# A change to a kernel

A Trainium2 kernel in raw Bass for eight cores. Each change is traced through the code before it is run; then its result is given, and at the end why.

## The inputs

From the reference program:

~~~python
D_MODEL = 1024
BATCH = 1
SEQ = 512
DEPTH = 2
N_HEADS = 16
D_NOPE = 64
D_V = 64
D_CQ = 256
D_CKV = 128
IDX_HEADS = 8
IDX_DIM = 64
TOPK_MAX = 256
Q_BLOCK = 128
W_IN_COLS = D_CQ + D_CKV + IDX_DIM + IDX_HEADS
CONV_WIDTH = 31
D_FF = 4 * D_MODEL
NUM_BUCKETS = 32
MAX_EXACT = 16
MAX_DISTANCE = 128
EPS = 1e-6
N_ATTN_LAYERS = (DEPTH + 1) // 2
N_CONV_LAYERS = DEPTH // 2
kernel_name = "dsa_conformer_interleaved_hybrid"
_drawn_inputs = setup_inputs
def setup_inputs(seed: int = 0) -> dict:
    key = jax.random.key(seed)
    ks = iter(jax.random.split(key, 32))
    nrm = lambda shape, scale: jax.random.normal(next(ks), shape, jnp.float32) * scale
    gain = lambda shape: 1.0 + 0.05 * jax.random.normal(next(ks), shape, jnp.float32)
    nA, nB, D = N_ATTN_LAYERS, N_CONV_LAYERS, D_MODEL
    return {
        "x": nrm((BATCH, SEQ, D), 1.0),
        "norm_mix": gain((DEPTH, D)),
        "norm_mlp": gain((DEPTH, D)),
        "norm_final": gain((D,)),
        "rel_bias": nrm((NUM_BUCKETS, N_HEADS), 0.5),
        "attn_w_in": nrm((nA, D, W_IN_COLS), D ** -0.5),
        "attn_q_norm": gain((nA, D_CQ)),
        "attn_kv_norm": gain((nA, D_CKV)),
        "attn_kidx_norm": gain((nA, IDX_DIM)),
        "attn_w_qidx": nrm((nA, D_CQ, IDX_HEADS * IDX_DIM), D_CQ ** -0.5),
        "attn_w_uq": nrm((nA, D_CQ, N_HEADS * D_NOPE), D_CQ ** -0.5),
        "attn_w_uk": nrm((nA, D_CKV, N_HEADS, D_NOPE), D_CKV ** -0.5),
        "attn_w_uv": nrm((nA, D_CKV, N_HEADS, D_V), D_CKV ** -0.5),
        "attn_w_o": nrm((nA, N_HEADS * D_V, D), (N_HEADS * D_V) ** -0.5),
        "conv_w_pw1": nrm((nB, D, 2 * D), D ** -0.5),
        "conv_b_pw1": nrm((nB, 2 * D), 0.02),
        "conv_w_dw": nrm((nB, CONV_WIDTH, D), CONV_WIDTH ** -0.5),
        "conv_b_dw": nrm((nB, D), 0.02),
        "conv_ln_g": gain((nB, D)),
        "conv_ln_b": nrm((nB, D), 0.02),
        "conv_w_pw2": nrm((nB, D, D), D ** -0.5),
        "conv_b_pw2": nrm((nB, D), 0.02),
        "mlp_w_up": nrm((DEPTH, D, D_FF), D ** -0.5),
        "mlp_w_down": nrm((DEPTH, D_FF, D), D_FF ** -0.5),
    }
def setup_inputs(seed=0):
    import zlib
    import numpy as np
    out = dict(_drawn_inputs(seed))
    spreads = {}
    factors = {'attn_kv_norm': 3.133,
     'conv_b_pw1': 6.557,
     'conv_b_dw': 3.889,
     'conv_ln_b': 7.811,
     'conv_b_pw2': 4.455,
     'conv_ln_g': 3.833}
    for name, (base, spread) in spreads.items():
        noise = np.random.default_rng([zlib.crc32(name.encode()), seed]).standard_normal(out[name].shape)
        drawn = base * np.exp(spread * noise) if base else spread * noise
        out[name] = __import__('jax').numpy.asarray(drawn.astype(out[name].dtype))
    for name, factor in factors.items():
        out[name] = (out[name] * factor).astype(out[name].dtype)
    return out
~~~

## The kernel

This version passes the check below. Parts that the changes do not touch are left out, as marked.

~~~python
from contextlib import ExitStack
import concourse.bass as bass
from concourse import mybir
from concourse.alu_op_type import AluOpType as ALU
F32 = mybir.dt.float32
ACT = mybir.ActivationFunctionType
AXIS = mybir.AxisListType
CORES = 8
P = 128
SEQ, D, D_FF = 512, 1024, 4096
KT = D // P
HEADS, D_HEAD = 16, 64
# ... lines 13 to 21 left out
OWN = SEQ // CORES
HALO = 32
ROWS = OWN + HALO
KB = SEQ // P
NEAR = SEQ - ROWS - MAX_DISTANCE
BAND = SEQ - NEAR
REV = ROWS - 1 + BAND
# ... lines 29 to 47 stand in the diff
BATCH = 4
TAP_GROUPS, FIRST_SUMMED = 4, 2
SCALAR_BATCHES = ((1, 3, 5, 7), (1, 3, 5, 7), (1, 3), (1, 3, 7))
VECTOR_BATCHES = (((0,), (2,), (4,), (6,)), ((0,), (2,), (4,), (6,)), ((0, 2), (4, 6), (5, 7)), ((0, 2), (4, 5, 6)))
SUM_ORDER = {2: ("v0", "s0", "v1", "s1", "v2"), 3: ("s0", "v0", "s1", "s2", "v1")}
SCALAR_DONE = [sum(len(b) for b in SCALAR_BATCHES[:g]) for g in range(TAP_GROUPS)]
# ... lines 54 to 56 left out
TAP_STEPS = 11
# ... lines 58 to 60 left out
def program(nc, keys_t, own_t, own_x, causal, vectors, w_in, rel_bias, buckets, w_qidx, w_uq, w_uk, w_uv, b_pw1,
# ... lines 62 to 64 left out
    with ctx:
        def sb(name, shape, dt=F32):
            return ctx.enter_context(nc.sbuf_tensor(name, shape, dt))
        def sem(name):
            return ctx.enter_context(nc.semaphore(name))
        ring = sb("ring", [P, RING, CHUNK])
        attn_b = sb("attn_b", [P, 4096])
        sa = sb("sa", [P, 4096])
        sc = sb("sc", [P, 5120])
        x = sb("x", [ROWS, D])
# ... lines 75 to 81 stand in the diff
            return ap.rearrange("p (k n) -> p k n", n=n)
        attn_a = ring[:, EARLY:RING, :].rearrange("p c n -> p (c n)")
        band = tiles(attn_a[0:ROWS, 0:HEADS * BAND], BAND)
        ckv = tiles(attn_a[:, 3584:4096], P)
        lg = tiles(attn_a[0:ROWS, 4096:4096 + HEADS * SEQ], SEQ)
# ... lines 87 to 94 left out
        relu_s = tiles(sa[0:ROWS, 2624:3648], SEQ)
        score = sc[0:ROWS, 0:512]
        pT, oT, o = tiles(sc[:, 1536:2304], KB * ROWS), tiles(sc[:, 3840:4608], ROWS), tiles(sc[0:ROWS, 512:768], P)
        caus = sc[0:ROWS, 4608:5120]
        sqk, ssum = tiles(sc[:, 0:1024], SEQ), sc[:, 1024:1536]
# ... lines 100 to 108 stand in the diff
        act_taps, tap_sums, dve_taps = ([attn_b[:, 512 * i:512 * i + 512].rearrange("p (m j n) -> p m j n", m=2, n=OWN)
                                         for i in r] for r in (range(4), range(4, 6), range(6, 8)))
        extra_taps = sc[:, 1792:2304].rearrange("p (m j n) -> p m j n", m=2, n=OWN)
# ... lines 112 to 121 stand in the diff
        wsc = small[0:ROWS, 40:48]
        m8 = small[0:ROWS, 48:56]
        rmax, nmax, sums, rsum = (small[0:ROWS, 56 + 16 * i:72 + 16 * i] for i in range(4))
        ms, rr = [small[0:ROWS, 120 + i:121 + i] for i in range(4)], [small[0:ROWS, 124 + i:125 + i] for i in range(4)]
        ms3 = [small[0:OWN, 222 + i:223 + i] for i in range(2)]
        mean = small[:, 128:192]
        inv, root, step = (sc[:, 1536 + OWN * i:1536 + OWN * i + OWN] for i in range(3))
# ... lines 129 to 150 stand in the diff
        x_in = [sem(f"x_in{i}") for i in range(len(X_PARTS))]
        ring_in = [sem(f"ring_in{i}") for i in range(RING)]
        def col(v, k=0):
            return vec[:, v + k:v + k + 1]
        def at(c):
# ... lines 156 to 163 stand in the diff
            return ps[:, 4 + g, :].rearrange("p (m j n) -> p m j n", m=2, n=OWN)
        def in_batch(b):
            return min(BATCH, TAPS - BATCH * b)
        def slot_free(sp, c):
            if c >= RING:
                sp.wait_ge(used, c - RING + 1)
# ... lines 170 to 178 left out
        def _(sp):
            sp.dma_start(vec[:, :], vectors).then_inc(vec_in, 16)
            for i, (first, end) in enumerate(X_PARTS):
                sp.dma_start(xkT[:, first:end, :], keys_t[:, first:end, :]).then_inc(x_in[i], 16)
                sp.dma_start(win[:, first:end, :], w_in[:, first:end, :]).then_inc(x_in[i], 16)
# ... lines 184 to 191 left out
            sp.wait_ge(rev_rdy, 1)
# ... lines 193 to 196 left out
            for c in range(CHUNKS):
                slot_free(sp, c)
                sp.dma_start(at(c), weights[c]).then_inc(ring_in[c % RING], 16)
                if c == C_MLP0 + 12:
                    sp.wait_ge(x_rdy, 2)
                    sp.dma_start(bp1.rearrange("p k n -> p (k n)"), b_pw1.to_broadcast([ROWS, 2 * D])).then_inc(bias_in, 16)
                    sp.dma_start(bp2, b_pw2.to_broadcast([OWN, D])).then_inc(bias_in, 16)
                    sp.dma_start(nfin, norm_final.to_broadcast([OWN, D])).then_inc(nfin_in, 16)
            sp.wait_ge(y_rdy, 2)
            sp.dma_start(out, y).then_inc(out_done, 16)
            sp.wait_ge(out_done, 16)
        @block.gpsimd
        def _(pool):
            pool.memset(ident[:, :], 0.0).then_inc(const_rdy, 1)
            pool.memset(ones[:, :], 1.0).then_inc(const_rdy, 1)
            pool.wait_ge(const_rdy, 2)
# ... lines 213 to 235 left out
        def _(act):
# ... lines 237 to 272 left out
            act.activation(ckvT, ps[:, 6, :], ACT.Copy, scale=col(V_KVN)).then_inc(kT_rdy, 1)
            act.wait_ge(qi_mm, 1)
            act.activation(qiT.rearrange("p k n -> p (k n)"), ps[:, 4, 0:4 * ROWS], ACT.Copy).then_inc(qi_rdy, 1)
# ... lines 276 to 279 left out
            for h in range(IDX_HEADS):
# ... lines 281 to 283 left out
                act.activation(relu_s[:, h % 2, :], ps[0:ROWS, 3 + h % 2, :], ACT.Relu).then_inc(sc_relu, 1)
            queries(0)
            queries(1)
            def take_values(*parts):
                for n in parts:
                    act.wait_ge(val_mm, n + 1)
                    act.activation(val[:, n // 2, 512 * (n % 2):512 * (n % 2) + 512], ps[:, 3 - n % 2, :],
                                   ACT.Copy).then_inc(val_rdy, 1)
            take_values(0, 1)
            latents = qlT.rearrange("p (g m e) n -> p g e m n", m=4, e=2)
            for n in range(4):
                act.wait_ge(ql_mm, n + 1)
                act.activation(latents[:, n % 2, n // 2], tiles(ps[:, (1, 4, 5, 0)[n], 0:4 * ROWS], ROWS),
                               ACT.Copy).then_inc(ql_rdy, 1)
            take_values(2, 3)
            load_table(ACT.Exp)
            for h in range(HEADS):
# ... lines 301 to 303 left out
                act.activation(lg[:, h, :], ps[0:ROWS, 6 + h % 2, :], ACT.Copy).then_inc(lg_rdy, 1)
            for t in range(HEADS + 5):
# ... lines 306 to 310 left out
                if 0 <= h < HEADS:
# ... lines 312 to 314 left out
                    act.activation(pT[:, h % 2, :], ps[:, h % 2, 0:KB * ROWS], ACT.Copy).then_inc(pt_rdy, 1)
                if t % 2 == 0 and t >= 6:
                    pair = (t - 6) // 2
                    act.wait_ge(ot_mm, pair + 1)
                    act.activation(oT[:, pair, :], ps[:, 4 + pair % 2, 0:ROWS], ACT.Copy).then_inc(ot_rdy, 1)
            def norm_stat(n, rows):
                act.wait_ge(x_rdy, 2 * n + 2)
# ... lines 322 to 363 stand in the diff
                act.wait_ge(ag_rdy, g + 1)
                act.activation(ag[:, g % 2, 256:512], ag[:, g % 2, 256:512], ACT.Sigmoid).then_inc(sig_rdy, 1)
            def multiply_taps(g, number):
                b = SCALAR_BATCHES[g][number]
                if g > FIRST_SUMMED:
                    if number < len(SCALAR_BATCHES[g - 1]):
                        act.wait_ge(batch_summed, summed(g - 1, f"s{number}"))
                elif g:
                    act.wait_ge(tap, tap_added(g - 1, number))
                for m in range(2):
                    for i in range(BATCH * b, BATCH * b + in_batch(b)):
                        w = col(V_DW, TAPS * (2 * g + m) + i)
                        first = number == i - BATCH * b == 0
# ... lines 377 to 380 left out
            def take_gated(g):
                act.wait_ge(ut_mm, g + 1)
                half = tiles(ps[:, 2 + g % 2, 0:2 * ROWS], ROWS)
                two = slice(2 * g, 2 * g + 2)
                act.activation(uT[:, two, 0:OWN], half[:, :, 0:OWN], ACT.Copy).then_inc(ut_rdy, 1)
                act.activation(uT[:, two, OWN:ROWS], half[:, :, OWN:ROWS], ACT.Copy, scale=col(V_HALO)).then_inc(ut_rdy, 1)
            take_gated(0)
            for g in range(4):
                act.wait_ge(ut_rdy, 2 * g + 2)
# ... lines 390 to 395 left out
            for half in range(2):
                t = slice(HALF * OWN * half, HALF * OWN * (half + 1))
                act.wait_ge(dev_rdy, half + 1)
                act.activation(dsq[:, t], dev[:, t], ACT.Square, scale=D ** -0.5).then_inc(dsq_rdy, 1)
# ... lines 400 to 402 left out
            for k in range(KT):
                t = slice(OWN * k, OWN * k + OWN)
                act.wait_ge(z_rdy, k // HALF + 1)
                act.activation(sz[:, t], z[:, t], ACT.Silu, scale=col(V_LNG, k), bias=col(V_LNB, k)).then_inc(silu_rdy, 1)
# ... lines 407 to 409 left out
            for half in range(2):
                t = slice(512 * half, 512 * half + 512)
                act.wait_ge(x_rdy, 7 + half)
                act.activation(last_squares[:, half, :], x[0:OWN, t], ACT.Square, scale=D ** -0.5,
                               accum_out=ms3[half]).then_inc(ss_rdy, 1)
            square_root(root10[0:OWN, 0:1], inv10[0:OWN, 0:1])
            act.wait_ge(rr_rdy, 4)
            act.activation(y[:, 512:1024], y[:, 512:1024], ACT.Copy, scale=rr[3][0:OWN, :]).then_inc(y_rdy, 1)
        @block.vector
        def _(dve):
            links = [0]
            def link(ins):
                links[0] += 1
                ins.then_inc(chain, 1)
                dve.wait_ge(chain, links[0])
            roots = [0]
            def inverse_root(dst, v, i, y, t):
# ... lines 427 to 432 left out
                return dve.tensor_tensor(dst, y, t, ALU.mult)
            def row_inverse_root(dst, mean_square, rows):
                v = v10[0:rows, 0:1]
                link(dve.tensor_scalar(v, mean_square, EPS, None, ALU.add))
                return inverse_root(dst, v, inv10[0:rows, 0:1], root10[0:rows, 0:1], step10[0:rows, 0:1])
# ... lines 438 to 448 stand in the diff
                dve.tensor_scalar(win[:, k, :], win[:, k, :], col(V_MIX0, k), None, ALU.mult).then_inc(win_rdy, 1)
            dve.wait_ge(own_stat, 1)
            dve.wait_ge(ones_rdy, 3)
            dve.tensor_scalar(v10[0:ROWS, 9:10], sso, EPS, None, ALU.add)
            dve.tensor_scalar(v5[0:ROWS, 4:5], sso, EPS, None, ALU.add)
            dve.wait_ge(ss_mm, 1)
            link(dve.tensor_scalar(v5[:, 0:4], ps[:, 5, 0:4], EPS, None, ALU.add))
            dve.wait_ge(stat_rdy, 2 * KB)
            dve.wait_ge(own_stat, 2)
# ... lines 458 to 466 left out
            dve.wait_ge(rev_mm, 1)
            dve.tensor_copy(revs, ps[0:HEADS, 7, 0:REV]).then_inc(rev_rdy, 1)
            dve.wait_ge(cqT_mm, 1)
            for n in range(2):
                dve.tensor_scalar(cqT[:, n, :], ps[:, 5, 128 * n:128 * n + ROWS], col(V_QN, n), None, ALU.mult).then_inc(
                    cqT_rdy, 1)
            for b in range(KB):
                dve.wait_ge(ckv_rdy, b + 1)
                dve.tensor_scalar(tiles(kid[:, b, :], IDX_DIM), ps[:, b, D_CKV:KV_COLS].unsqueeze(1).to_broadcast([P, 2, IDX_DIM]),
                                  r10[:, 4 + b:5 + b], None, ALU.mult).then_inc(kid_rdy, 1)
            dve.wait_ge(kT_mm, 2)
            dve.tensor_scalar(kidT, ps[:, 7, :], col(V_KIN), None, ALU.mult).then_inc(kT_rdy, 1)
            dve.wait_ge(caus_in, 16)
            dve.wait_ge(cq_rdy, 2)
            for h in range(IDX_HEADS):
# ... lines 482 to 484 left out
                dve.scalar_tensor_tensor(score, relu_s[:, h % 2, :], wsc[:, h:h + 1], score if h else caus, ALU.mult,
                                         ALU.add).then_inc(sc_acc, 1)
# ... lines 487 to 492 left out
            dve.tensor_scalar(score, score, TAKEN, MASKED, ALU.not_equal, ALU.mult).then_inc(mask_rdy, 1)
            dve.wait_ge(mask_rdy, 1)
            dve.tensor_tensor(score, score, caus, ALU.add).then_inc(mask_rdy, 1)
            dve.wait_ge(mask_rdy, 2)
            for t in range(HEADS + 4):
                if t < HEADS:
# ... lines 499 to 502 left out
                    dve.tensor_scalar(nmax[:, t:t + 1], rmax[:, t:t + 1], -1.0, None, ALU.mult).then_inc(nm_rdy, 1)
                if t % 2 == 1 and t >= 5:
                    pair = (t - 5) // 2
                    two = slice(2 * pair, 2 * pair + 2)
                    dve.wait_ge(ex_rdy, 2 * pair + 2)
                    dve.reciprocal(rsum[:, two], sums[:, two]).then_inc(rc_rdy, 1)
                    dve.wait_ge(rc_rdy, pair + 1)
                    dve.wait_ge(pv_mm, 2 * pair + 2)
                    if pair >= 2:
# ... lines 512 to 521 stand in the diff
                    four = slice(4 * half, 4 * half + 4)
                    dve.tensor_tensor(dst[:, four, :], tiles(ps[:, 2 + half, 0:4 * rows], rows),
# ... lines 524 to 557 stand in the diff
            dve.wait_ge(rr_rdy, 2)
            dve.wait_ge(bias_in, 32)
            def gates(g):
                dve.wait_ge(used, C_PW1 + 2 * g + 2)
                if g >= 2:
                    dve.wait_ge(u_rdy, g - 1)
                dve.scalar_tensor_tensor(ag[:, g % 2, :], ps[0:ROWS, g % 2, :], rr[1], bp1[:, g, :], ALU.mult,
                                         ALU.add).then_inc(ag_rdy, 1)
# ... lines 566 to 571 left out
            def convolve(g):
                sums, first = tap_sums[g % 2], TAP_STEPS * g
                def multiply(number, dst):
                    dve.tensor_tensor(dst, *windows(g, VECTOR_BATCHES[g][number][0]), ALU.mult).then_inc(tap, 1)
                def add(products, after):
                    dve.wait_ge(tap, first + after)
                    n = products.shape[2]
                    dve.tensor_tensor(sums[:, :, 0:n, :], sums[:, :, 0:n, :], products, ALU.add).then_inc(tap, 1)
# ... lines 580 to 582 left out
                dve.wait_ge(ut_rdy, 2 * g + 2)
# ... lines 584 to 588 left out
                dve.wait_ge(tap, first + 5)
# ... lines 590 to 596 left out
                dve.wait_ge(tap, first + TAP_STEPS)
                dve.tensor_reduce(tiles(conv, OWN)[:, 2 * g:2 * g + 2, :], sums.rearrange("p m j n -> p m n j"), AXIS.X,
                                  ALU.add).then_inc(conv_rdy, 1)
            def take_sums(g):
                dve.wait_ge(batch_summed, summed(g, SUM_ORDER[g][-1]))
                dve.tensor_reduce(tiles(conv, OWN)[:, 2 * g:2 * g + 2, :], batch_sums(g).rearrange("p m j n -> p m n j"), AXIS.X,
                                  ALU.add).then_inc(conv_rdy, 1)
            def multiply_for_sums(g):
                dve.wait_ge(ut_rdy, 2 * g + 2)
# ... lines 606 to 632 left out
            dve.wait_ge(mean_mm, 1)
            link(dve.tensor_scalar(mean, ps[:, 4, 0:OWN], 1.0 / D, None, ALU.mult))
            for half in range(2):
                t = slice(HALF * OWN * half, HALF * OWN * (half + 1))
                dve.tensor_tensor(tiles(dev[:, t], OWN), tiles(conv[:, t], OWN), over(mean, HALF), ALU.subtract).then_inc(
                    dev_rdy, 1)
            dve.wait_ge(var_mm, 1)
            link(dve.tensor_reduce(variance, ps[:, 5, 0:HALF * OWN].rearrange("p (k n) -> p n k", n=OWN), AXIS.X, ALU.add))
            link(dve.tensor_scalar(variance, variance, EPS, None, ALU.add))
            link(inverse_root(rstd, variance, inv, root, step))
            for half in range(2):
                t = slice(HALF * OWN * half, HALF * OWN * (half + 1))
# ... lines 645 to 666 stand in the diff
                t = slice(512 * half, 512 * half + 512)
                dve.wait_ge(x_rdy, 7 + half)
                last = dve.tensor_tensor(y[:, t], x[0:OWN, t], nfin[:, t], ALU.mult)
            link(last)
            dve.wait_ge(ss_rdy, 5)
            link(dve.tensor_tensor(ms3[0], ms3[0], ms3[1], ALU.add))
            row_inverse_root(rr[3][0:OWN, :], ms3[0], OWN).then_inc(rr_rdy, 1)
            dve.wait_ge(rr_rdy, 4)
            dve.tensor_scalar(y[:, 0:512], y[:, 0:512], rr[3][0:OWN, :], None, ALU.mult).then_inc(y_rdy, 1)
        @block.tensor
        def _(pe):
# ... lines 678 to 680 left out
            pe.wait_ge(const_rdy, 3)
            keep_clock("first inputs", 6)
            for k in range(KT + 1):
                if k < KT:
                    pe.wait_ge(win_rdy, k + 1)
                    for b in range(KB):
                        last = pe.matmul(ps[:, b, 0:KV_COLS], xkT[:, k, P * b:P * b + P], win[:, k, 0:KV_COLS], start=k == 0,
                                         stop=k == KT - 1)
                        if k == KT - 1:
                            last.then_inc(kv_mm, 1)
# ... lines 691 to 695 left out
            last.then_inc(own_mm, 1)
            pe.wait_ge(rel_in, 32)
            pe.matmul(ps[0:HEADS, 7, 0:REV], relb, onehot, start=True, stop=True).then_inc(rev_mm, 1)
            pe.wait_ge(ssum_add, KT)
            for b in range(KB):
                last = pe.matmul(ps[:, 5, b:b + 1], ssum[:, P * b:P * b + P], ones[:, 0:1], start=True, stop=True)
            last.then_inc(ss_mm, 1)
# ... lines 703 to 708 left out
            pe.wait_ge(ckv_rdy, KB)
# ... lines 710 to 765 left out
            def values(h):
                pair, e = h // 2, h % 2
                pe.wait_ge(pt_rdy, h + 1)
                if e == 0 and pair >= 2:
                    pe.wait_ge(o_rdy, pair - 1)
                for k in range(KB):
# ... lines 772 to 787 stand in the diff
                if t == 2:
                    keep_clock("first probabilities", 5)
                if t < HEADS:
                    pe.wait_ge(ex_rdy, t + 1)
                    if t >= 2:
# ... lines 793 to 799 left out
                if t % 2 == 0 and 4 <= t < HEADS + 4:
                    pair = (t - 4) // 2
                    pe.wait_ge(o_rdy, pair + 1)
                    if pair >= 2:
                        pe.wait_ge(ot_rdy, pair - 1)
                    pe.transpose(ps[:, 4 + pair % 2, 0:ROWS], o[:, pair % 2, :], ident[0:ROWS, 0:ROWS]).then_inc(ot_mm, 1)
                if t % 2 == 0 and t >= 6:
                    out_product((t - 6) // 2)
            def transposed_rows(n, rows):
                for half in range(2):
                    pe.wait_ge(x_rdy, 2 * n + half + 1)
                    for t in range(4):
                        k = 4 * half + t
# ... lines 813 to 869 stand in the diff
                for j in range(GROUPS):
                    if j + 2 < GROUPS:
                        up(j + 2)
                    if j + 1 < GROUPS:
                        by_feature(j + 1)
# ... lines 875 to 886 stand in the diff
                if g >= 2:
                    pe.wait_ge(ut_rdy, 2 * g - 2)
                for t in range(2):
                    last = pe.transpose(ps[:, 2 + g % 2, ROWS * t:ROWS * t + ROWS], u[:, g % 2, P * t:P * t + P],
                                        ident[0:ROWS, 0:ROWS])
                last.then_inc(ut_mm, 1)
# ... lines 893 to 898 left out
            for g in range(4):
                if g >= 2:
                    pe.wait_ge(ag_rdy, g - 1)
                for part in range(2):
                    c = C_PW1 + 2 * g + part
                    if g == 0:
                        pe.wait_ge(xg_rdy, 3 + part)
# ... lines 906 to 912 left out
                    last.then_inc(used, 1)
            def sum_batch(g, name):
# ... lines 915 to 921 left out
                first, last = (summed(g, SUM_ORDER[g][i]) for i in (0, -1))
# ... lines 923 to 933 left out
            mean_sums(3).then_inc(mean_mm, 1)
            keep_clock("deviations", 0)
            for half in range(2):
                pe.wait_ge(dsq_rdy, half + 1)
                last = pe.matmul(ps[:, 5, 0:HALF * OWN], ones[:, :], dsq[:, HALF * OWN * half:HALF * OWN * (half + 1)],
# ... lines 939 to 949 stand in the diff
def kernel(**inputs):
    import math as _math
    import numpy as _np
    import concourse.bacc as _bacc
    from concourse import mybir as _mybir
    from concourse.bass_utils import run_bass_kernel_spmd as _run
    a = {name: _np.asarray(v) for name, v in inputs.items()}
    def by_partition(w):
        return _np.ascontiguousarray(w.reshape(-1, P, w.shape[-1]).transpose(1, 0, 2))
# ... lines 959 to 971 stand in the diff
        return order
    pw1 = a["conv_w_pw1"][0].reshape(D, 2, 4, 256).transpose(2, 0, 1, 3).reshape(4, D, 512)
# ... lines 974 to 980 stand in the diff
    c_q, c_kv, k_idx, w_idx = _np.split(w_in, [D_CQ, D_CQ + D_CKV, D_CQ + D_CKV + IDX_DIM], axis=1)
    vectors = [cols(a["norm_mix"][0]), cols(a["norm_mlp"][0]), cols(a["norm_mix"][1]), cols(a["norm_mlp"][1]),
               cols(a["attn_q_norm"][0]), cols(a["conv_b_dw"][0]), cols(a["conv_ln_g"][0]), cols(a["conv_ln_b"][0]),
               a["conv_w_dw"][0][::-1].T.reshape(KT, P, TAPS).transpose(1, 0, 2).reshape(P, KT * TAPS),
               cols(a["attn_kv_norm"][0]), _np.concatenate([a["attn_kidx_norm"][0]] * 2)[:, None]]
# ... lines 986 to 1000 left out
    xs = a["x"][0]
    rows, slots = _np.arange(ROWS), _np.arange(SEQ)
    maps = []
    for core in range(CORES):
# ... lines 1005 to 1007 left out
        own = _np.ascontiguousarray(keys[::-1][:ROWS])
        token = newest - SEQ + 1 + slots
        visible = (slots[None, :] <= SEQ - 1 - rows[:, None]) & (token[None, :] >= 0)
        halo = _np.full((P, 1), 1.0 if core else 0.0, _np.float32)
# ... lines 1012 to 1022 left out
~~~

## The check

Each version is built for the chip and then run in the instruction-level simulator with its race detector on. The run must end, and the outputs must be finite and agree with the reference within bounds. A version can fail by a data race, a semaphore race, a deadlock, NaN or inf, wrong values, a read of memory that it has not written, or a refusal by the build. The simulator fills memory that was never written with NaN and refuses most reads of bytes that still belong to an earlier tile.

## Change 1, to the kernel above

~~~diff
--- before.py
+++ after.py
@@ -29,19 +29,19 @@
 X_PARTS = ((0, 1), (1, 2), (2, 4), (4, 6), (6, 8))
 X_PART = tuple(i for i, (first, end) in enumerate(X_PARTS) for _ in range(first, end))
 CHUNK = 2048
-FF = 512
+FF = 1024
 GROUPS = D_FF // FF
 C_WO, C_MLP0 = 0, 4
-C_PW1 = C_MLP0 + 4 * GROUPS
+C_PW1 = C_MLP0 + 8 * GROUPS
 C_PW2 = C_PW1 + 8
 C_MLP1 = C_PW2 + 4
-CHUNKS = C_MLP1 + 4 * GROUPS
+CHUNKS = C_MLP1 + 8 * GROUPS
 RING, EARLY = 18, 10
 def mlp_chunk(layer, kind, j):
     first = (C_MLP0, C_MLP1)[layer]
     if kind == "up":
-        return first + (2 * j if j < 2 else 4 * j - 4)
-    return first + min(4 * j + 6, 4 * GROUPS - 2 * (GROUPS - j))
+        return first + (4 * j if j < 2 else 8 * j - 8)
+    return first + min(8 * j + 12, 8 * GROUPS - 4 * (GROUPS - j))
 V_MIX0, V_MLP0, V_MIX1, V_MLP1, V_QN, V_BDW, V_LNG, V_LNB, V_DW = 0, 8, 16, 24, 32, 34, 42, 50, 58
 V_KVN = V_DW + KT * TAPS
 V_KIN, V_HALO, V_ALL = V_KVN + 1, V_KVN + 2, V_KVN + 3
@@ -75,7 +75,6 @@
         vec = sb("vec", [P, V_ALL])
         ident = sb("ident", [P, P])
         ones = sb("ones", [P, P])
-        fold_own, fold_halo = sb("fold_own", [P, OWN]), sb("fold_halo", [P, OWN])
         small = sb("small", [P, 240])
         ps = ctx.enter_context(nc.psum_tensor("ps", [P, 8, 512], F32))
         def tiles(ap, n):
@@ -100,9 +99,9 @@
         junk = sc[:, 2304:3328]
         relb, onehot, revs = sc[0:NB, 3328:3344], sc[0:NB, 3344:3344 + REV], sc[0:HEADS, 3840:3840 + REV]
         bp1, bp2, nfin = tiles(sa[0:ROWS, 0:2048], 512), sa[0:OWN, 2048:3072], sa[0:OWN, 3072:4096]
-        up_sum, up_part = tiles(sc[0:ROWS, 0:1024], FF), tiles(attn_b[0:ROWS, 0:1024], FF)
-        relu_h, hT0 = attn_b[:, 1024:1408], [tiles(attn_b[:, 1408 + 384 * b:1792 + 384 * b], ROWS) for b in range(2)]
-        own_parts, halo_parts = tiles(attn_b[:, 0:1024], FF), tiles(attn_b[:, 2176:3200], FF)
+        relu_own, relu_halo = tiles(attn_b[:, 0:1024], 512), tiles(attn_b[:, 1024:1536], 256)
+        hid_own = [attn_b[:, 1536 + 512 * b:2048 + 512 * b] for b in range(2)]
+        hid_halo = [attn_b[:, 2560 + 256 * b:2816 + 256 * b] for b in range(2)]
         xg = tiles(sc[:, 1024:1792], ROWS)
         h3T, ag, u = tiles(sc[:, 1792:2560], ROWS), tiles(sc[0:ROWS, 2560:3584], 512), tiles(sc[0:ROWS, 3584:4096], 256)
         uT, conv, dev, dsq = tiles(sc[:, 4096:4864], ROWS), sc[:, 0:512], sc[:, 512:1024], sc[:, 1024:1536]
@@ -112,10 +111,8 @@
         vec_taps = {2: (*tap_sums, dve_taps[0]), 3: (dve_taps[1], act_taps[3])}
         further_taps = {2: dve_taps[1], 3: extra_taps}
         z, sz, squares = sc[:, 2560:3072], sc[:, 3072:3584], sc[:, 2560:3584]
-        up_sum1, up_part1 = tiles(sc[0:OWN, 0:1024], FF), tiles(attn_b[0:OWN, 0:1024], FF)
-        relu_h1, hT1 = attn_b[:, 1024:1280], [tiles(sc[:, 1024 + 256 * b:1280 + 256 * b], OWN) for b in range(2)]
         x3g = tiles(sc[:, 1536:2048], OWN)
-        last_squares = tiles(sc[0:OWN, 0:1024], FF)
+        last_squares = tiles(sc[0:OWN, 0:1024], 512)
         y = sc[0:OWN, 3584:4608]
         v5, ms9, v10, r10 = small[:, 0:5], small[:, 5:14], small[:, 14:24], small[:, 24:34]
         sso = small[0:ROWS, 34:35]
@@ -129,22 +126,22 @@
         inv10, root10, step10 = (small[:, 192 + 10 * i:202 + 10 * i] for i in range(3))
         variance, rstd = sc[:, 1728:1792], sc[:, 4608:4672]
         (vec_in, own_in, xo_in, rel_in, caus_in, wq_in, wu_in, rev_out, band_in, bias_in, out_done, const_rdy,
-         fold_rdy, win_rdy, sqk_rdy, ssum_add, ss_mm, rev_mm, rev_rdy, kv_mm, own_mm, stat_rdy, own_stat, ckv_rdy,
+         win_rdy, sqk_rdy, ssum_add, ss_mm, rev_mm, rev_rdy, kv_mm, own_mm, stat_rdy, own_stat, ckv_rdy,
          kid_rdy, cq_rdy, kT_mm, kT_rdy, cqT_mm, cqT_rdy, qi_mm, qi_rdy, qh_mm, qh_rdy, sc_mm, sc_relu, sc_acc, taken,
          mask_rdy, ql_mm, ql_rdy, lg_mm, lg_rdy, bias_added, lgd_rdy, nm_rdy, ex_rdy, rc_rdy, pt_mm, pt_rdy, pv_mm,
-         o_rdy, ot_mm, ot_rdy, x_rdy, ss_rdy, rr_rdy, used, xt_mm, xg_rdy, part_rdy, sum_rdy, hrelu_rdy, hid_rdy, ht_mm,
-         own_part, halo_part, fold_mm, chain, ag_rdy, sig_rdy, u_rdy, ut_mm, ut_rdy, tap, mean_mm, dev_rdy, dsq_rdy,
+         o_rdy, ot_mm, ot_rdy, x_rdy, ss_rdy, rr_rdy, used, xt_mm, xg_rdy, relu_rdy, hid_rdy, ht_mm,
+         halo_mm, chain, ag_rdy, sig_rdy, u_rdy, ut_mm, ut_rdy, tap, mean_mm, dev_rdy, dsq_rdy,
          var_mm, z_rdy, silu_rdy, bp2_add, table_rdy, act_taps_rdy, conv_rdy, val_mm, val_rdy, inv_rdy, root_rdy,
          ones_rdy, y_rdy, nfin_in, batch_summed, vec_taps_rdy) = (
             sem(name) for name in (
                 "vec_in", "own_in", "xo_in", "rel_in", "caus_in", "wq_in", "wu_in", "rev_out", "band_in", "bias_in",
-                "out_done", "const_rdy", "fold_rdy", "win_rdy", "sqk_rdy", "ssum_add", "ss_mm", "rev_mm", "rev_rdy",
+                "out_done", "const_rdy", "win_rdy", "sqk_rdy", "ssum_add", "ss_mm", "rev_mm", "rev_rdy",
                 "kv_mm", "own_mm", "stat_rdy", "own_stat", "ckv_rdy", "kid_rdy", "cq_rdy", "kT_mm", "kT_rdy",
                 "cqT_mm", "cqT_rdy", "qi_mm", "qi_rdy", "qh_mm", "qh_rdy", "sc_mm", "sc_relu", "sc_acc", "taken",
                 "mask_rdy", "ql_mm", "ql_rdy", "lg_mm", "lg_rdy", "bias_added", "lgd_rdy", "nm_rdy", "ex_rdy",
                 "rc_rdy", "pt_mm", "pt_rdy", "pv_mm", "o_rdy", "ot_mm", "ot_rdy", "x_rdy", "ss_rdy", "rr_rdy",
-                "used", "xt_mm", "xg_rdy", "part_rdy", "sum_rdy", "hrelu_rdy", "hid_rdy", "ht_mm", "own_part",
-                "halo_part", "fold_mm", "chain", "ag_rdy", "sig_rdy", "u_rdy", "ut_mm", "ut_rdy", "tap", "mean_mm",
+                "used", "xt_mm", "xg_rdy", "relu_rdy", "hid_rdy", "ht_mm",
+                "halo_mm", "chain", "ag_rdy", "sig_rdy", "u_rdy", "ut_mm", "ut_rdy", "tap", "mean_mm",
                 "dev_rdy", "dsq_rdy", "var_mm", "z_rdy", "silu_rdy", "bp2_add", "table_rdy", "act_taps_rdy",
                 "conv_rdy", "val_mm", "val_rdy", "inv_rdy", "root_rdy", "ones_rdy", "y_rdy", "nfin_in",
                 "batch_summed", "vec_taps_rdy"))
@@ -156,8 +153,10 @@
             return ring[:, c % RING, :]
         def chunk_wait(engine, c):
             engine.wait_ge(ring_in[c % RING], 16 * (c // RING + 1))
-        def product_wait(engine, layer, kind, j, chunks=2):
-            engine.wait_ge(used, mlp_chunk(layer, kind, j) + chunks)
+        def product_wait(engine, layer, kind, j):
+            engine.wait_ge(used, mlp_chunk(layer, kind, j) + 4)
+        def own_half(half):
+            return ps[OWN * half:OWN * half + OWN, 6, :]
         def tap_added(g, number):
             return TAP_STEPS * g + (3, 7, 9, 11)[number]
         def batch_sums(g):
@@ -322,42 +321,34 @@
                 act.activation(squares[0:rows, :] if n else junk[0:rows, :], x[0:rows, :], ACT.Square, scale=D ** -0.5,
                                accum_out=ms[n][0:rows, :]).then_inc(ss_rdy, 1)
             def mlp(layer):
-                part, relu, hidden = (up_part1, relu_h1, hT1) if layer else (up_part, relu_h, hT0)
-                def take_parts(j):
+                def take_rows(j):
                     n, b = GROUPS * layer + j, j % 2
                     product_wait(act, layer, "up", j)
                     if j >= 2:
-                        act.wait_ge(sum_rdy, n - 1)
-                    last = act.activation(part[0:OWN, b, :], ps[OWN:P, b, :], ACT.Copy)
+                        act.wait_ge(ht_mm, n - 1)
+                    last = act.activation(relu_own[:, b, :], ps[:, b, :], ACT.Relu)
                     if not layer:
-                        last = act.activation(part[OWN:ROWS, b, :], ps[HALO:2 * HALO, 2 + b, :], ACT.Copy)
-                    last.then_inc(part_rdy, 1)
+                        last = act.activation(relu_halo[:, b, :], ps[:, 2 + b, 0:256], ACT.Relu)
+                    last.then_inc(relu_rdy, 1)
                 def take_hidden(j):
                     n, b = GROUPS * layer + j, j % 2
                     act.wait_ge(ht_mm, n + 1)
-                    if j:
-                        act.wait_ge(hid_rdy, n)
-                    if layer:
-                        act.activation(relu, ps[:, 2 + b, 0:4 * OWN], ACT.Relu).then_inc(hrelu_rdy, 1)
-                    else:
-                        act.activation(relu, ps[:, b, 0:4 * ROWS], ACT.Relu).then_inc(hrelu_rdy, 1)
                     if j >= 2:
                         product_wait(act, layer, "down", j - 2)
-                    act.wait_ge(hrelu_rdy, n + 1)
-                    act.activation(hidden[b].rearrange("p k n -> p (k n)"), relu, ACT.Square).then_inc(hid_rdy, 1)
-                take_parts(0)
-                take_parts(1)
+                    last = act.activation(hid_own[b], ps[:, 5, :], ACT.Square)
+                    if not layer:
+                        last = act.activation(hid_halo[b], ps[:, 7, 0:256], ACT.Square)
+                    last.then_inc(hid_rdy, 1)
+                take_rows(0)
+                take_rows(1)
                 take_hidden(0)
                 for j in range(GROUPS):
                     if j + 2 < GROUPS:
-                        take_parts(j + 2)
+                        take_rows(j + 2)
                     if j + 1 < GROUPS:
                         take_hidden(j + 1)
             norm_stat(0, ROWS)
             mlp(0)
-            for half in range(2):
-                product_wait(act, 0, "down", GROUPS - 1, half + 1)
-                act.activation(own_parts[:, half, :], ps[:, 6 + half, :], ACT.Copy).then_inc(own_part, 1)
             norm_stat(1, ROWS)
             square_root(root10[0:ROWS, 0:1], inv10[0:ROWS, 0:1])
             def gate(g):
@@ -438,11 +429,6 @@
             dve.memset(v10[:, 9:10], 1.0).then_inc(ones_rdy, 1)
             dve.memset(ms9[:, 8:9], 1.0).then_inc(ones_rdy, 1)
             dve.memset(v5[:, 4:5], 1.0).then_inc(ones_rdy, 1)
-            dve.wait_ge(const_rdy, 3)
-            dve.memset(fold_halo[:, HALO:OWN], 0.0).then_inc(fold_rdy, 1)
-            dve.tensor_tensor(fold_own[:, :], ident[:, 0:OWN], ident[:, OWN:P], ALU.add).then_inc(fold_rdy, 1)
-            dve.wait_ge(fold_rdy, 2)
-            dve.tensor_tensor(fold_halo[:, 0:HALO], fold_own[:, 0:HALO], fold_own[:, HALO:OWN], ALU.add).then_inc(fold_rdy, 1)
             dve.wait_ge(vec_in, 16)
             for k in range(KT):
                 dve.wait_ge(x_in[X_PART[k]], 32)
@@ -512,10 +498,14 @@
                         dve.wait_ge(ot_mm, pair - 1)
                     dve.tensor_tensor(tiles(o[:, pair % 2, :], D_HEAD), tiles(ps[0:ROWS, 2 + pair % 2, 0:P], D_HEAD),
                                       rsum[:, two].unsqueeze(2).to_broadcast([ROWS, 2, D_HEAD]), ALU.mult).then_inc(o_rdy, 1)
+            dve.wait_ge(halo_mm, 1)
+            for q in range(4):
+                t = slice(256 * q, 256 * q + 256)
+                dve.tensor_tensor(x[OWN:ROWS, t], ps[HALO * q:HALO * q + HALO, 7, 0:256], x[OWN:ROWS, t], ALU.add)
             dve.wait_ge(used, C_MLP0)
             for half in range(2):
                 t = slice(512 * half, 512 * half + 512)
-                dve.tensor_tensor(x[:, t], ps[0:ROWS, 6 + half, :], x[:, t], ALU.add).then_inc(x_rdy, 1)
+                dve.tensor_tensor(x[0:OWN, t], own_half(half), x[0:OWN, t], ALU.add).then_inc(x_rdy, 1)
             def scaled_tiles(n, dst, rows, gain):
                 for half in range(2):
                     dve.wait_ge(xt_mm, 2 * n + half + 1)
@@ -524,34 +514,20 @@
                                       vec[:, gain + 4 * half:gain + 4 * half + 4].unsqueeze(2).to_broadcast([P, 4, rows]),
                                       ALU.mult).then_inc(xg_rdy, 1)
             scaled_tiles(0, xg, ROWS, V_MLP0)
-            def mlp(layer):
-                total, part = (up_sum1, up_part1) if layer else (up_sum, up_part)
-                def take_sums_of(j):
-                    n, b = GROUPS * layer + j, j % 2
-                    dve.wait_ge(part_rdy, n + 1)
-                    if j >= 2:
-                        dve.wait_ge(ht_mm, n - 1)
-                    last = dve.tensor_tensor(total[0:OWN, b, :], ps[0:OWN, b, :], part[0:OWN, b, :], ALU.add)
-                    if not layer:
-                        halo = total[OWN:ROWS, b, :]
-                        link(dve.tensor_tensor(halo, ps[0:HALO, 2 + b, :], part[OWN:ROWS, b, :], ALU.add))
-                        link(dve.tensor_tensor(halo, ps[2 * HALO:3 * HALO, 2 + b, :], halo, ALU.add))
-                        last = dve.tensor_tensor(halo, ps[3 * HALO:P, 2 + b, :], halo, ALU.add)
-                    last.then_inc(sum_rdy, 1)
-                for j in range(GROUPS):
-                    take_sums_of(j)
             dve.wait_ge(ss_rdy, 1)
             link(dve.tensor_scalar(ms[0], ms[0], EPS, None, ALU.add))
             dve.reciprocal(rr[0], ms[0]).then_inc(rr_rdy, 1)
-            mlp(0)
             dve.wait_ge(rr_rdy, 1)
-            for half in range(2):
-                product_wait(dve, 0, "down", GROUPS - 1, half + 1)
-                dve.tensor_copy(halo_parts[:, half, :], ps[:, 4 + half, :]).then_inc(halo_part, 1)
+            dve.wait_ge(halo_mm, 2)
+            for q in range(4):
+                t = slice(256 * q, 256 * q + 256)
+                dve.scalar_tensor_tensor(x[OWN:ROWS, t], ps[HALO * q:HALO * q + HALO, 4, 0:256], rr[0][OWN:ROWS, :],
+                                         x[OWN:ROWS, t], ALU.mult, ALU.add)
+            product_wait(dve, 0, "down", GROUPS - 1)
             for half in range(2):
                 t = slice(512 * half, 512 * half + 512)
-                dve.wait_ge(fold_mm, half + 1)
-                dve.scalar_tensor_tensor(x[:, t], ps[0:ROWS, half, :], rr[0], x[:, t], ALU.mult, ALU.add).then_inc(x_rdy, 1)
+                dve.scalar_tensor_tensor(x[0:OWN, t], own_half(half), rr[0][0:OWN, :], x[0:OWN, t], ALU.mult,
+                                         ALU.add).then_inc(x_rdy, 1)
             scaled_tiles(1, h3T, ROWS, V_MIX1)
             dve.wait_ge(ss_rdy, 2)
             row_inverse_root(rr[1], ms[1], ROWS).then_inc(rr_rdy, 1)
@@ -645,22 +621,19 @@
                 zt = tiles(z[:, t], OWN)
                 dve.tensor_tensor(zt, tiles(dev[:, t], OWN), over(rstd, HALF), ALU.mult).then_inc(z_rdy, 1)
             dve.wait_ge(bp2_add, 1)
+            dve.wait_ge(used, C_MLP1)
             for half in range(2):
                 t = slice(512 * half, 512 * half + 512)
-                dve.wait_ge(used, C_PW2 + 3 + half)
-                link(dve.tensor_tensor(x[0:OWN, t], ps[0:OWN, 6 + half, :], x[0:OWN, t], ALU.add))
-                dve.tensor_tensor(x[0:OWN, t], ps[OWN:P, 6 + half, :], x[0:OWN, t], ALU.add).then_inc(x_rdy, 1)
+                dve.tensor_tensor(x[0:OWN, t], own_half(half), x[0:OWN, t], ALU.add).then_inc(x_rdy, 1)
             scaled_tiles(2, x3g, OWN, V_MLP1)
             dve.wait_ge(ss_rdy, 3)
             link(dve.tensor_scalar(ms[2][0:OWN, :], ms[2][0:OWN, :], EPS, None, ALU.add))
             dve.reciprocal(rr[2][0:OWN, :], ms[2][0:OWN, :]).then_inc(rr_rdy, 1)
-            mlp(1)
             dve.wait_ge(rr_rdy, 3)
+            product_wait(dve, 1, "down", GROUPS - 1)
             for half in range(2):
                 t = slice(512 * half, 512 * half + 512)
-                product_wait(dve, 1, "down", GROUPS - 1, half + 1)
-                link(dve.scalar_tensor_tensor(x[0:OWN, t], ps[0:OWN, 6 + half, :], rr[2][0:OWN, :], x[0:OWN, t], ALU.mult, ALU.add))
-                dve.scalar_tensor_tensor(x[0:OWN, t], ps[OWN:P, 6 + half, :], rr[2][0:OWN, :], x[0:OWN, t], ALU.mult,
+                dve.scalar_tensor_tensor(x[0:OWN, t], own_half(half), rr[2][0:OWN, :], x[0:OWN, t], ALU.mult,
                                          ALU.add).then_inc(x_rdy, 1)
             dve.wait_ge(nfin_in, 16)
             for half in range(2):
@@ -772,16 +745,30 @@
                     last = pe.matmul(ps[0:ROWS, 2 + pair % 2, D_HEAD * e:D_HEAD * e + D_HEAD], pT[:, e, ROWS * k:ROWS * k + ROWS],
                                      val[:, k, D_HEAD * h:D_HEAD * h + D_HEAD], start=k == 0, stop=k == KB - 1)
                 last.then_inc(pv_mm, 1)
+            def own_product(side, w, bank, first, last):
+                n = w.shape[1] // 2
+                for half in range(2):
+                    mm = pe.matmul(ps[OWN * half:OWN * half + OWN, bank, 0:n], side, w[:, n * half:n * half + n],
+                                   start=first, stop=last)
+                return mm
+            def halo_product(side, w, bank, first, last):
+                n = w.shape[1] // 4
+                for q in range(4):
+                    mm = pe.matmul(ps[HALO * q:HALO * q + HALO, bank, 0:n], side, w[:, n * q:n * q + n], start=first, stop=last)
+                return mm
             def out_product(pair):
                 c = C_WO + pair // 2
                 pe.wait_ge(ot_rdy, pair + 1)
                 chunk_wait(pe, c)
-                for half in range(2):
-                    first = 1024 * (pair % 2) + 512 * half
-                    last = pe.matmul(ps[0:ROWS, 6 + half, :], oT[:, pair, :], at(c)[:, first:first + 512], start=pair == 0,
-                                     stop=pair == KT - 1)
+                w, first, last = tiles(at(c), D)[:, pair % 2, :], pair == 0, pair == KT - 1
                 if pair % 2:
-                    last.then_inc(used, 1)
+                    mm = halo_product(oT[:, pair, OWN:ROWS], w, 7, first, last)
+                    if last:
+                        mm.then_inc(halo_mm, 1)
+                    own_product(oT[:, pair, 0:OWN], w, 6, first, last).then_inc(used, 1)
+                else:
+                    own_product(oT[:, pair, 0:OWN], w, 6, first, last)
+                    halo_product(oT[:, pair, OWN:ROWS], w, 7, first, last)
             pe.wait_ge(val_rdy, 2 * KB)
             keep_clock("exponentials", 5)
             for t in range(HEADS + 5):
@@ -813,57 +800,62 @@
                         last = pe.transpose(ps[:, 2 + half, rows * t:rows * t + rows], x[0:rows, P * k:P * k + P],
                                             ident[0:rows, 0:rows])
                     last.then_inc(xt_mm, 1)
-            def own_products(c, sides, bank, first, last):
-                for pair in range(2):
-                    for e in range(2):
-                        t = 2 * pair + e
-                        mm = pe.matmul(ps[OWN * e:OWN * e + OWN, bank, :], sides[t][:, 0:OWN], at(c)[:, FF * t:FF * t + FF],
-                                       start=first and pair == 0, stop=last and pair == 1)
-                return mm
-            def halo_products(c, sides, bank, first, last):
-                for t in range(4):
-                    mm = pe.matmul(ps[HALO * t:HALO * t + HALO, bank, :], sides[t][:, OWN:ROWS], at(c)[:, FF * t:FF * t + FF],
-                                   start=first, stop=last)
-                return mm
-            def product(c, sides, own_bank, halo_bank, first, last):
+            def product(c, own, halo, own_bank, halo_bank, first, last):
                 chunk_wait(pe, c)
-                if halo_bank is None:
-                    mm = own_products(c, sides, own_bank, first, last)
+                w = tiles(at(c), D)
+                def own_rows():
+                    own_product(own[0], w[:, 0, :], own_bank, first, False)
+                    return own_product(own[1], w[:, 1, :], own_bank, False, last)
+                def halo_rows():
+                    halo_product(halo[0], w[:, 0, :], halo_bank, first, False)
+                    return halo_product(halo[1], w[:, 1, :], halo_bank, False, last)
+                if halo is None:
+                    mm = own_rows()
                 elif c % 2:
-                    halo_products(c, sides, halo_bank, first, last)
-                    mm = own_products(c, sides, own_bank, first, last)
+                    mm = halo_rows()
+                    if last and own_bank == 6:
+                        mm.then_inc(halo_mm, 1)
+                    mm = own_rows()
                 else:
-                    own_products(c, sides, own_bank, first, last)
-                    mm = halo_products(c, sides, halo_bank, first, last)
+                    own_rows()
+                    mm = halo_rows()
                 mm.then_inc(used, 1)
             def mlp(layer):
-                rows = OWN if layer else ROWS
-                xs, hidden, total = (x3g, hT1, up_sum1) if layer else (xg, hT0, up_sum)
+                xs = x3g if layer else xg
                 def up(j):
                     n = GROUPS * layer + j
                     if j >= 2:
-                        pe.wait_ge(sum_rdy, n - 1)
-                        if not layer:
-                            pe.wait_ge(hrelu_rdy, n - 1)
-                    for part in range(2):
-                        if j == 0:
-                            pe.wait_ge(xg_rdy, 4 * layer + part + 1)
-                        product(mlp_chunk(layer, "up", j) + part, [xs[:, 4 * part + t, :] for t in range(4)], j % 2,
-                                None if layer else 2 + j % 2, part == 0, part == 1)
+                        pe.wait_ge(relu_rdy, n - 1)
+                    for part in range(4):
+                        if j == 0 and part % 2 == 0:
+                            pe.wait_ge(xg_rdy, 4 * layer + part // 2 + 1)
+                        two = [xs[:, 2 * part + i, :] for i in range(2)]
+                        product(mlp_chunk(layer, "up", j) + part, [t[:, 0:OWN] for t in two],
+                                None if layer else [t[:, OWN:ROWS] for t in two], j % 2, 2 + j % 2, part == 0, part == 3)
                 def by_feature(j):
                     n, b = GROUPS * layer + j, j % 2
-                    pe.wait_ge(sum_rdy, n + 1)
-                    if layer and j >= 2:
-                        pe.wait_ge(hrelu_rdy, n - 1)
+                    pe.wait_ge(relu_rdy, n + 1)
+                    if j:
+                        pe.wait_ge(hid_rdy, n)
                     for t in range(4):
-                        last = pe.transpose(ps[:, 2 + b if layer else b, rows * t:rows * t + rows],
-                                            total[:, b, P * t:P * t + P], ident[0:rows, 0:rows])
+                        last = pe.transpose(ps[:, 5, P * t:P * t + P], relu_own[:, b, P * t:P * t + P], ident[:, :])
+                    if not layer:
+                        for t in range(2):
+                            last = pe.transpose(ps[:, 7, P * t:P * t + P], relu_halo[:, b, P * t:P * t + P], ident[:, :])
                     last.then_inc(ht_mm, 1)
+                def own_side(j, f):
+                    first = P * (f % 4) + OWN * (f // 4)
+                    return hid_own[j % 2][:, first:first + OWN]
+                def halo_side(j, f):
+                    first = P * (f % 2) + HALO * (f // 2)
+                    return hid_halo[j % 2][:, first:first + HALO]
                 def down(j):
                     pe.wait_ge(hid_rdy, GROUPS * layer + j + 1)
-                    for half in range(2):
-                        product(mlp_chunk(layer, "down", j) + half, [hidden[j % 2][:, t, :] for t in range(4)], 6 + half,
-                                None if layer else 4 + half, j == 0, j == GROUPS - 1)
+                    for part in range(4):
+                        two = range(2 * part, 2 * part + 2)
+                        product(mlp_chunk(layer, "down", j) + part, [own_side(j, f) for f in two],
+                                None if layer else [halo_side(j, f) for f in two], 6, 4, j == 0 and part == 0,
+                                j == GROUPS - 1 and part == 3)
                 up(0)
                 up(1)
                 by_feature(0)
@@ -875,12 +867,6 @@
                     down(j)
             transposed_rows(0, ROWS)
             mlp(0)
-            pe.wait_ge(fold_rdy, 3)
-            for half in range(2):
-                pe.wait_ge(own_part, half + 1)
-                pe.matmul(ps[0:OWN, half, :], fold_own[:, :], own_parts[:, half, :], start=True, stop=True)
-                pe.wait_ge(halo_part, half + 1)
-                pe.matmul(ps[OWN:P, half, :], fold_halo[:, :], halo_parts[:, half, :], start=True, stop=True).then_inc(fold_mm, 1)
             transposed_rows(1, ROWS)
             def gated_tiles(g):
                 pe.wait_ge(u_rdy, g + 1)
@@ -939,11 +925,10 @@
                                  start=half == 0, stop=half == 1)
             last.then_inc(var_mm, 1)
             keep_clock("gated rows", 0)
-            for part in range(2):
-                pe.wait_ge(silu_rdy, 4 * part + 4)
-                for half in range(2):
-                    product(C_PW2 + 2 * part + half, [sz[:, OWN * k:OWN * k + OWN] for k in range(4 * part, 4 * part + 4)],
-                            6 + half, None, part == 0, part == 1)
+            for part in range(4):
+                pe.wait_ge(silu_rdy, 2 * part + 2)
+                product(C_PW2 + part, [sz[:, OWN * k:OWN * k + OWN] for k in range(2 * part, 2 * part + 2)], None, 6, None,
+                        part == 0, part == 3)
             keep_clock("second pointwise sums", 0)
             transposed_rows(2, OWN)
             mlp(1)
@@ -959,13 +944,9 @@
     def chunks(w, tiles_each):
         t = by_partition(w)
         return [t[:, i:i + tiles_each].reshape(P, CHUNK) for i in range(0, t.shape[1], tiles_each)]
-    def halves(w):
-        t = by_partition(w)
-        return [_np.ascontiguousarray(t[:, i:i + 4, 512 * h:512 * h + 512]).reshape(P, CHUNK)
-                for i in range(0, t.shape[1], 4) for h in range(2)]
     def mlp_chunks(up, down):
-        ups = [chunks(up[:, FF * j:FF * j + FF], 4) for j in range(GROUPS)]
-        downs = [halves(down[FF * j:FF * j + FF]) for j in range(GROUPS)]
+        ups = [chunks(up[:, FF * j:FF * j + FF], 2) for j in range(GROUPS)]
+        downs = [chunks(down[FF * j:FF * j + FF], 2) for j in range(GROUPS)]
         order = ups[0] + ups[1]
         for j in range(GROUPS):
             order += (ups[j + 2] if j + 2 < GROUPS else []) + downs[j]
@@ -974,7 +955,7 @@
     weights = _np.stack(
         chunks(a["attn_w_o"][0], 2) + mlp_chunks(a["mlp_w_up"][0], a["mlp_w_down"][0])
         + [c for g in range(4) for c in chunks(pw1[g], 4)]
-        + halves(a["conv_w_pw2"][0]) + mlp_chunks(a["mlp_w_up"][1], a["mlp_w_down"][1]))
+        + chunks(a["conv_w_pw2"][0], 2) + mlp_chunks(a["mlp_w_up"][1], a["mlp_w_down"][1]))
     def cols(v):
         return v.reshape(-1, P).T
     w_in = a["attn_w_in"][0]
~~~

### Trace

1. The diff, hunk by hunk.
 - Constants: FF 512→1024, so GROUPS 8→4; `C_PW1`, `CHUNKS`, `mlp_chunk` rewritten.
 - Buffers: fold tiles removed; `relu_own` attn_b 0:1024, `relu_halo` 1024:1536, `hid_own` 1536:2560, `hid_halo` 2560:3072; layer-1 sums and hT1 dropped; `last_squares` width now the literal 512.
 - Semaphores: fold, part, sum, hrelu, own_part, halo_part removed; `relu_rdy`, `halo_mm` added.
 - Helpers: `product_wait` adds 4; `own_half` is bank 6, 64 partitions per half.
 - Scalar: `take_rows`, `take_hidden` (banks 0-3, 5, 7).
 - Vector: folds gone; halo adds from banks 7 and 4, own adds from bank 6.
 - Tensor: `own_product`, `halo_product`, `out_product`, `product`, mlp, pw2.
 - Host: every MLP and pw2 chunk is two K tiles of 1024 columns.

2. Chunk numbers. The host order is up0, up1, up2, down0, up3, down1, down2, down3, at offsets 0, 4, 8, 12, 16, 20, 24, 28. `mlp_chunk` up gives 0, 4, 8, 16. Down gives min(12,16)=12, min(20,20)=20, min(28,24)=24, min(36,28)=28. PE runs up(0), up(1), by_feature(0), then `up(j + 2)`, `by_feature(j + 1)`, `down(j)`: the same order. Each `product` increments `used` once and out_product four times in all, so `used` = c+1 after chunk c. The layer still has 32 chunks; C_PW1=36, C_MLP1=48, CHUNKS=80. Counts agree.

3. Out projection. Chunk `tiles(at(c), D)[:, pair % 2, :]` is [128,1024]. `own_product` writes partitions 0:64 and 64:128 of bank 6 with columns 0:512 and 512:1024. `halo_product` writes 32 partitions per q of bank 7, 256 columns each. Does one `start` clear a sibling's bits? The Trainium skill's PSUM page gives the zero region as the bank times the written quadrants; halves hold quadrants {0,1} and {2,3}, and each q holds one. No overlap. Pair 7 is odd: halo first with `halo_mm`=1, then own with `used`=4. Both chains end with all eight pairs accumulated.

4. Vector residual. After `halo_mm` 1, four adds read `ps[HALO * q:..., 7, 0:256]` into x[64:96], while PE may be writing bank 6: different bank. Each add has one PSUM input and one SBUF input, so no two-SBUF-quadrant case. The halo adds carry no increment: can PE transpose x too early? They are followed on Vector by `x[0:OWN, t]` adds with `.then_inc(x_rdy, 1)`; the PSUM page calls Vector's queue strict FIFO, and the held rule does not let a later one pass. All four precede even x_rdy 1, so `pe.wait_ge(x_rdy, ...)` covers x[64:96] and bank 7's last read. The own adds wait `used` 4, and bank 6 is complete.

5. Up product, layer 0. Part 0 waits xg_rdy 1, part 2 waits xg_rdy 2, with tiles 2·part and 2·part+1: parts 0,1 need tiles 0-3, the first half. Banks: own 0/1, halo 2/3. Bank 2 was read by scaled_tiles half 0, closed by xg_rdy 1; bank 3 is first written in up(1), after xg_rdy 2. For j=2, `relu_rdy >= n - 1` = 1: group 0's relu read banks 0 and 2. For j=3, 2. Layer 1, j=2: n=6, wait 5 = group 4 taken. Good.

6. Scalar and PE loop, deadlock question. Scalar: rows0, rows1, hidden0, rows2, hidden1, rows3, hidden2, hidden3. rows2 needs used 16 and ht_mm 1. by_feature(1) needs relu_rdy 2 and hid_rdy 1; down(0) needs hid_rdy 1. up(3) needs relu_rdy 2. rows3 needs used 24, ht_mm 2. by_feature(2) needs relu_rdy 3, hid_rdy 2. hidden2 needs ht_mm 3 and down(0) used 20, issued before by_feature(2). hidden3 needs down(1), used 28, issued before by_feature(3). Every wait looks backwards; no cycle.

7. Slot reuse. relu_own[b] is rewritten after ht_mm n−1, when group n−2 was transposed. hid_own[b] is rewritten after down(j−2). Banks 5 and 7 are single: `if j: pe.wait_ge(hid_rdy, n)` waits for Scalar's squares of the preceding group. At layer 1, j=0, bank 5 last held the variance sums, whose Vector read precedes z_rdy, silu_rdy and pw2. Closed.

8. Layout. relu_own row 64·half+r, column c is feature 512·half+c. Transpose t puts feature 512·half+128t at bank-5 columns 128t+64·half. `P * (f % 4) + OWN * (f // 4)` picks f=3 → 384 (feature 384) and f=7 → 448 (feature 512+384=896=128·7). Halo: row 32q+r is feature 256q+c; f=5 → 128+64=192, t=1, q=2: feature 512+128=640=128·5. Down chunk part holds K tiles 2·part, 2·part+1, matching `two`. All 128 partitions and 512 (256) columns are written before Relu reads them, so no unwritten PSUM.

9. Down accumulation. own[0] and halo[0] of part 0, j=0 start banks 6 and 4; own[1] and halo[1] always pass start False; the stop is at j=3, part 3. Nothing else writes banks 6 or 4 meanwhile. Before the first start, bank 6's residual read is closed by x_rdy 2, bank 4's oT copy by ot_rdy 8. The last chunk is 35, odd, so `if last and own_bank == 6` fires once: halo_mm 2. Layer 1 has halo None and does not touch it. A count of 2 cannot meet the first wait early, because PE's second increment depends on Vector passing it.

10. Final layer-0 adds. `rr[0][OWN:ROWS, :]` and x[64:96] both start at partition 64; rr_rdy 1 was waited. x is read by norm_stat(0) (ss_rdy 1) and PE transposes (xt_mm 2) before being overwritten. Own adds wait used 36. transposed_rows(1) then reuses banks 2, 3, whose relu reads are closed by relu_rdy 4 in by_feature(3). pw1's banks 0, 1 likewise.

11. attn_b aliases. Writing it from layer 0 follows used 8, behind every printed attention consumer through x_rdy and xg_rdy; the attention's own attn_b map is left out. The tap tiles at 0:4096 come after ut_rdy, past all down products. In layer 1 the taps were consumed before conv_rdy and mean_mm. `squares` at sc 2560:3584 overwrites sz only after x_rdy 6, which follows used 48.

12. pw2: four parts wait silu_rdy 2, 4, 6, 8, with tiles 2·part and 2·part+1, bank 6; `take_sums(2)` read that bank before mean_mm. Vector waits used 48, x_rdy 5, 6. Layer-1 xg_rdy waits are 5 and 6, matching. Final wait: used 80.

13. Removed parts. Vector's `const_rdy` wait goes with the only printed Vector reads of ident; PE keeps its own. The name and string lists of the semaphores line up. SBUF shrinks. SP's `x_rdy` 2 wait before chunk 17 needs only chunks 0-3, so the ring is not starved.

14. Forecast: no fault met. The riskiest new access is the un-incremented halo add to x[64:96] read by PE and Scalar; the later `x_rdy` increments on the same Vector queue close it. Left-out lines hold some risk.

Verdict before the run: it passes the check (chance of passing: 87 in 100).

### Result

The version passed the check. It also gave the right result on a Trainium2 chip.

## Why change 1 passed

A near version failed with a data race:

~~~text
RaceCondition: Single-core race (core 0)
READ(ring) without proper synchronization with prior op WRITE(ring) that updates ring_in12 to 32, but this READ only waited on ring_in12 >= 16. The prior op is SDMA packets on HWDGE queue of SP (qSPDynamicHW) engines 0,1,2,3,4,5,6,7,8,9,10,11,12,13,14,15 (#53 on engine 0).
Prior Instruction I-131 :  SP DMACopy wait:S[used]>=13 out=[dt.float32@ring_set+24576:[[36864, 128], [1, 2048]]] in=[dt.float32@weights_set+7864320:[[2048, 128], [1, 2048]]] queue=qSPDynamicHW mode=Copy oob_is_err=True cce_op=AluOpType.bypass single_packet=False ant_dge_precooked=True  update:S[ring_in12]+=16
[cut]
~~~

From that version to this one:

~~~diff
--- before.py
+++ after.py
@@ -41,6 +41,6 @@
     first = (C_MLP0, C_MLP1)[layer]
     if kind == "up":
-        return first + (4 * j if j < 2 else 8 * j - 4)
-    return first + min(8 * j + 8, 8 * GROUPS - 4 * (GROUPS - j))
+        return first + (4 * j if j < 2 else 8 * j - 8)
+    return first + min(8 * j + 12, 8 * GROUPS - 4 * (GROUPS - j))
 V_MIX0, V_MLP0, V_MIX1, V_MLP1, V_QN, V_BDW, V_LNG, V_LNB, V_DW = 0, 8, 16, 24, 32, 34, 42, 50, 58
 V_KVN = V_DW + KT * TAPS
~~~

The near version broke the chunk numbering, which matters because the ring treats `used` as "every chunk below this is read". By the code, `slot_free` lets chunk c overwrite its slot once `used` reaches `c - RING + 1`. That is safe only if PE reads chunks in numerical order.

PE runs `up(0)`, `up(1)`, then `up(2)` before `down(0)`. The host stacks them in that order too: `order += (ups[j + 2] if j + 2 < GROUPS else []) + downs[j]`. With `8 * j - 8` and `8 * j + 12`, up 2 starts at chunk 4+8=12 and down 0 at 4+12=16, so the thirteenth chunk that PE finishes, counting the four of the out projection, is chunk 12.

The near version's formulas gave down 0 chunk 4+8=12 and up 2 chunk 4+12=16. PE still ran up 2 first, so its first chunk raised `used` to 13 while chunk 12 was unread. The message agrees: I-131 waits `S[used]>=13` and copies from weight offset 7864320, which is 30 × 262144, so chunk 30, into ring offset 24576, which is slot 12. The READ waited only for `ring_in12 >= 16`, chunk 12's count; it is likely a `down(0)` matmul, since the message does not name it. Only these two lines differ.

The trace in hindsight. The forecast was right. Step 2 decided it: it matched the host order, `mlp_chunk` and PE's order, so that "`used` = c+1 after chunk c"; it did not spell out the slot reuse that depends on this. 

Step 4 says the "held rule does not let a later one pass" without applying it. Applied, the Vector page's model does close it: the last halo add writes from partition 64 and the next own add from partition 0, so the own add is held until earlier Vector instructions finish.

Step 11 leans on the left-out attention map of `attn_b`, as it admits. The simulator pass settles these doubts for the checker; the separate chip run gave the right result.

To carry over. When a change regroups weight chunks in a ring freed by one running count, list the host's stacking order, the index formula and the consumer's reading order side by side and check that they agree chunk by chunk.
